# A change to a kernel

A Trainium2 kernel in raw Bass. Each change is traced through the code before it is run; then its result is given, and at the end why.

## The inputs

From the reference program:

~~~python
D_MODEL = 1024
BATCH = 1
SEQ = 1024
DEPTH = 1
DEC_BATCH = 8
DEC_SEQ = 8
PAST_LEN = 8192
PAGE_SIZE = 128
N_META = 16
H_R = 8
HD_R = 64
C_R = H_R * HD_R
D_W_LORA = 64
D_A_LORA = 64
D_G_LORA = 128
P_R = 3 * C_R + D_W_LORA + D_A_LORA + D_G_LORA
LNX_EPS = 64e-5
H_A = 8
H_KV = 4
HD_A = 64
C_A = H_A * HD_A
C_KV = H_KV * HD_A
H_IDX = 8
D_IDX = 64
TOPK_MAX = 256
P_A = C_A + 2 * C_KV + H_IDX * D_IDX + H_IDX + D_IDX
ROPE_THETA = 500000.0
ROT_FRAC = 4
Q_BLOCK = 128
P_G = 2 * D_MODEL
N_IN = P_R + P_A + P_G
D_FF = ((8 * D_MODEL // 3 + 127) // 128) * 128
CONV_W = 3
RMS_EPS = 1e-6
kernel_name = 'hybrid_rwkv7_dsa_step'
~~~

The reference program's inputs, by name, type and shape:

~~~text
x_prompt: float32 [1, 1024, 1024]
x_sample: float32 [8, 8, 1024]
cache_k: float32 [1, 640, 128, 4, 64]
cache_v: float32 [1, 640, 128, 4, 64]
cache_kidx: float32 [1, 640, 128, 64]
state_rwkv: float32 [1, 8, 8, 64, 64]
state_rwkv_shift: float32 [1, 8, 1792]
state_ffn_conv: float32 [1, 8, 2, 2816]
page_table: int32 [8, 64]
meta_tokens: float32 [16, 1024]
norm1_g: float32 [1, 1024]
w_in: float32 [1, 1024, 5448]
rwkv_mu: float32 [1, 1792]
rwkv_w0: float32 [1, 512]
rwkv_w_w2: float32 [1, 64, 512]
rwkv_a0: float32 [1, 512]
rwkv_w_a2: float32 [1, 64, 512]
rwkv_w_g2: float32 [1, 128, 512]
rwkv_k_k: float32 [1, 512]
rwkv_k_a: float32 [1, 512]
rwkv_r_k: float32 [1, 8, 64]
rwkv_lnx_g: float32 [1, 512]
rwkv_lnx_b: float32 [1, 512]
w_br_rwkv: float32 [1, 512, 1024]
w_br_attn: float32 [1, 512, 1024]
w_out: float32 [1, 1024, 1024]
norm2_g: float32 [1, 1024]
w_up: float32 [1, 1024, 5632]
conv_w: float32 [1, 3, 2816]
conv_b: float32 [1, 2816]
w_down: float32 [1, 2816, 1024]
final_norm_g: float32 [1024]
~~~

## The kernel

This version passes the check below. Parts that the changes do not touch are left out, as marked.

~~~python
import concourse.bass as bass
from concourse import mybir
from contextlib import ExitStack
F32 = mybir.dt.float32
I32 = mybir.dt.int32
U32 = mybir.dt.uint32
ALU = mybir.AluOpType
ACT = mybir.ActivationFunctionType
AX = mybir.AxisListType
D = 1024
KD = D // 128
N_META, SEQ = 16, 1024
TP = N_META + SEQ
NSEQ, QS = 8, 8
TS = NSEQ * QS
R = TP + TS
BLOCKS = [(r, min(128, R - r)) for r in range(0, R, 128)]
NB = len(BLOCKS)
EPS = 1e-6
HD = 64
P_R, P_A = 1792, 1608
CQ, CK, CQI, CKI, CV, CWI = 0, 512, 768, 1280, 1344, 1600
PAST, PAGE, NPAGES, NPOOL = 8192, 128, 64, 640
TOPK = 256
# ... lines 25 to 140 stand in the diff
                        pe.transpose(PT[:, 4 + j, 0:n], H[0:n, b % 2, CQI + 128 * j:CQI + 128 * j + 128],
                                     ident[0:n, 0:n])
                    for j in range(2):
# ... lines 144 to 168 stand in the diff
                    c, s = (cs[0:n, b, j:j + 1, :].to_broadcast([n, 21, 8]) for j in range(2))
                    dve.tensor_tensor(t[0:n, 0], x1, c, ALU.mult)
                    dve.tensor_tensor(t[0:n, 1], x2, s, ALU.mult)
                    dve.tensor_tensor(t[0:n, 2], x2, c, ALU.mult)
                    dve.tensor_tensor(t[0:n, 3], x1, s, ALU.mult)
                    dve.drain()
                    dve.tensor_tensor(x1, t[0:n, 0], t[0:n, 1], ALU.subtract)
# ... lines 176 to 188 stand in the diff
    QB = [(i, min(128, TP - 128 * i), min(128 * (i + 1), TP)) for i in (8, 7, 6, 5, 4, 3, 2, 1, 0)]
    chunks = lambda m: [(c, min(512, m - c)) for c in range(0, m, 512)]
    SEL = [j for j, (_, _, m) in enumerate(QB) if m > TOPK]
    NS = len(SEL)
    NT = P_R // 128
    NU = 3 * (NT + 2 * D // 128)
    with ExitStack() as sc:
        sc.enter_context(nc.cleanup_on_exit())
        def sb(name, shape, dt=F32):
            return sc.enter_context(nc.sbuf_tensor(f"dp_{name}", shape, dt))
        NR = 6
        RL = sb("RL", [128, NR, 512])
        SCORE = sb("SCORE", [128, sum(x for _, _, x in QB)])
        EQ, CUM, ones = (sb(n, [128, TP]) for n in ("EQ", "CUM", "ones"))
# ... lines 203 to 211 left out
        W = sb("W", [128, 2, KD, 256])
# ... lines 213 to 217 left out
        PS = sc.enter_context(nc.psum_tensor("dp_PS", [128, 8, 512], F32))
        PTB = [PS[:, x].rearrange("p (e n) -> p e n", e=4) for x in (4, 6)]
        PO = PS[:, 5]
        names = ("small_in", "later_in", "dotted", "rectified", "weighted", "scored", "peaked", "expd", "normed", "tiled",
                 "untiled", "summed", "placed", "zeroed", "padded", "turned",
# ... lines 223 to 230 stand in the diff
        NH = len(HEADS)
        size = lambda u: (QB[HEADS[u][0]][2], 128 if u == 0 else QB[HEADS[u][0]][1])
        pieces = lambda j: [(c, w, h) for c, w in chunks(QB[j][2]) for h in (range(8) if j else (None,))]
        ORDER = [SEL[1], SEL[0]] + SEL[2:]
        dots0 = {j: sum(len(pieces(x)) for x in ORDER[:ORDER.index(j)]) for j in SEL}
        first_col = [sum(x for _, _, x in QB[:j]) for j in range(NQ)]
# ... lines 237 to 248 left out
        bank = lambda f: PS[:, (4, 6)[f % 2]] if f < AHEAD else PS[:, 7]
# ... lines 250 to 256 left out
        with nc.Block() as block:
            @block.sync
            def _(sp):
                def load(p):
                    if p >= 2:
                        sp.wait_ge(product, 6 * (p - 1))
                    sp.dma_start(W[:, p % 2], I["w_rw"][:, p]).then_inc(w_in[p % 2], 16)
                def sends(u):
# ... lines 265 to 267 left out
                    if j == 2 and t >= NT:
                        sp.wait_ge(copied, u + 1)
                        sp.dma_start(gates[t - NT], PX[:, t % 2, 0:R]).then_inc(gate_out[t % 2], 16)
                    if j == 2 and t < NT:
                        sp.wait_ge(mixed, t + 1)
                        sp.dma_start(PM_dram[t], PMT[:, t % 2]).then_inc(pm_out[t % 2], 16)
                def send_rows(j):
                    i, n, m = QB[j]
# ... lines 276 to 288 stand in the diff
                                     allow_slow_non_contiguous=True).then_inc(early_in, 16)
                for v in range(AHEAD):
                    sends(v)
                for x, team in enumerate(teams):
# ... lines 293 to 296 left out
                        send_rows(j - 1)
                send_rows(NQ - 1)
                for i in range(2):
# ... lines 300 to 305 stand in the diff
            @block.tensor
            def _(pe):
                def unit(f, first=0, end=KD):
                    t, j = f // 3, f % 3
                    if first == 0 and f % 6 == 0:
                        pe.wait_ge(w_in[t // 2 % 2], 16 * (t // 4 + 1))
                    if first == 0 and f >= 2:
                        pe.wait_ge(copied, f - 1 if f < AHEAD else f)
# ... lines 314 to 319 left out
                def dot(j, p):
# ... lines 321 to 330 left out
                    pe.matmul(PS[0:n, dots % 4, 0:w], T["QIT"][a:a + HD, h // 2, 128 * i:128 * i + n],
                              T["KIT"][a:a + HD, c:c + w], start=True, stop=True).then_inc(dotted, 1)
                def gather(p):
                    c, w, _ = pieces(0)[p]
                    dots = dots0[0] + p
                    pe.wait_ge(rectified, dots + 1)
                    pe.wait_ge(turned, 2)
# ... lines 338 to 341 left out
                def scores(x):
                    team = teams[x]
                    j, first = HEADS[team[0]]
# ... lines 345 to 361 left out
                def tile_up(u):
                    m, n = size(u)
                    tiles = tile0[u]
                    pe.wait_ge(normed, u + 1)
                    for t, k in groups(m):
                        if tiles >= 2:
                            pe.wait_ge(untiled, tiles - 1)
# ... lines 369 to 372 left out
                        last.then_inc(tiled, 1)
                        tiles += 1
                def values(team):
                    j, first = HEADS[team[0]]
# ... lines 377 to 387 left out
                    last.then_inc(summed, len(team))
                def packed_values():
# ... lines 390 to 399 left out
                    last.then_inc(summed, 1)
                for d, (j, p) in enumerate(all_pieces):
                    if d == 4:
                        pe.wait_ge(padded, 1)
                        pe.transpose(PS[:, 5, 0:16], WD[:, :], ident[0:16, 0:16]).then_inc(turned, 1)
# ... lines 405 to 413 left out
                pe.wait_ge(copied, AHEAD)
# ... lines 415 to 435 left out
            def _(act):
                def evacuate(u):
# ... lines 438 to 441 left out
                    if j == 0:
                        if t >= 2:
                            act.wait_ge(mixed, min(t - 1, NT))
                        if t >= NT + 2:
                            act.wait_ge(gate_out[t % 2], 16 * ((t - NT) // 2))
                        if 2 <= t < NT:
                            act.wait_ge(pm_out[t % 2], 16 * (t // 2))
# ... lines 449 to 463 left out
                    act.drain().then_inc(copied, 1)
                def rectify(j, p):
# ... lines 466 to 473 left out
                    act.activation(RL[0:n, dots % NR, 0:w], PS[0:n, dots % 4, 0:w], ACT.Relu).then_inc(rectified, 1)
                def exponential(u):
                    m, n = size(u)
                    act.wait_ge(peaked, u + 1)
                    act.activation(P[0:n, u % 4, 0:m], P[0:n, u % 4, 0:m], ACT.Exp,
                                   bias=npeak[0:n, u % 4:u % 4 + 1], scale=HD ** -0.5,
                                   accum_out=den[0:n, u % 4:u % 4 + 1])
                    act.drain().then_inc(expd, 1)
                def untile(u):
                    m, n = size(u)
                    if u >= 2:
                        act.wait_ge(summed, u - 1)
                    for b, (t, k) in enumerate(groups(m)):
                        act.wait_ge(tiled, tile0[u] + b + 1)
# ... lines 488 to 495 left out
                def place(j):
                    i, n, m = QB[j]
                    act.wait_ge(summed, 8 * j + 1)
                    if j >= 2:
                        act.wait_ge(ya_out[j % 2], 16 * (j // 2))
# ... lines 501 to 527 left out
            def _(pool):
                for i in range(2):
                    pool.memset(PX[:, i, 0:1], 0.0)
                pool.drain().then_inc(zeroed, 1)
                for t in range(NT):
                    px, pm = PX[:, t % 2], PMT[:, t % 2]
                    seqs = px[:, 1 + TP:].rearrange("p (b q) -> p b q", q=9)
                    later_rows = pm[:, TP:R].rearrange("p (b q) -> p b q", q=8)
                    pool.wait_ge(copied, 3 * t + 3)
                    pool.tensor_tensor(pm[:, 0:TP], pm[:, 0:TP], px[:, 0:TP], ALU.add)
                    pool.tensor_tensor(later_rows, later_rows, seqs[:, :, 0:8], ALU.add)
                    pool.drain().then_inc(mixed, 1)
                pool.wait_ge(masked, 1)
                for h in range(8):
                    pool.dma_start(P[16 * h:16 * h + 16, 3, :], SCORE[0:16, 0:TP]).then_inc(spread, 16)
            @block.vector
            def _(dve):
# ... lines 545 to 550 left out
                def weigh(j, p):
# ... lines 552 to 558 left out
                    else:
                        dve.wait_ge(rectified, dots + 1)
                        rl, wi = RL[0:n, dots % NR, 0:w], T["WI"][0:n, i, h:h + 1]
# ... lines 562 to 573 left out
                def tally(values, op, result):
                    for x, j in enumerate(SEL):
                        i, n, m = QB[j]
                        dve.tensor_scalar(EQ[0:n, 0:m], scored_of(j), values(n, x), None, op, ALU.add,
                                          accum_out=result[0:n, x:x + 1])
# ... lines 579 to 633 left out
                        dve.tensor_copy(index[half, :, y, :], T["QIT"][half, :, 1024:TP])
# ... lines 635 to 639 left out
                def peak_of(u):
# ... lines 641 to 646 left out
                    dve.tensor_tensor_reduce(out=P[0:n, s, 0:m], in0=scores_of(u)[0:n, 0:m], in1=mask,
                                             scale=1.0, scalar=-3.4e38, op0=ALU.add, op1=ALU.max,
                                             accum_out=peak[0:n, s:s + 1])
# ... lines 650 to 694 left out
def sample_scores(nc, I, E, low, PM_dram, SC, ident):
    NR = 4 * 4
    with ExitStack() as sc:
# ... lines 698 to 702 left out
        KT = sb("KT", [128, 2, 64, 128])
        RL = sb("RL", [128, 8, 512])
# ... lines 705 to 710 left out
        PS = sc.enter_context(nc.psum_tensor("ss_PS", [128, 4, 512], F32))
        PW = sc.enter_context(nc.psum_tensor("ss_PW", [128, 2, 512], F32))
# ... lines 713 to 721 left out
            def _(sp):
                for dst, src in ((low["wa2"][0:64, :], I["w_w2"]), (low["wa2"][64:128, :], I["w_a2"]),
                                 (low["vec"][:, 0:4, :], I["rvec"][:, 0:4, :]), (low["vec"][:, 5, :], I["rvec"][:, 4, :]),
                                 (low["vec"][:, 6, :], I["lnb"])):
                    sp.dma_start(dst, src).then_inc(low_in, 16)
                sp.wait_ge(woven, 4)
                sp.dma_start(low["PML"][:, :, :], PM_dram.rearrange("t p n -> p t n")[:, 12:14]).then_inc(low_in, 16)
                sp.wait_ge(own_placed, 1)
                for p in range(4):
                    sp.dma_start(SC[64 + 16 * p:64 + 16 * p + 16, HALF - QS:HALF],
                                 SCQ[32 * p:32 * p + 16, :]).then_inc(own_sent, 16)
                for p in range(4):
                    sp.wait_ge(placed, 4 * p + 4)
                    for t in range(4):
                        rows = SCT[32 * t:32 * t + 16, p % 2].rearrange("p r n -> p (r n)")
                        early, late = SC[16 * p:16 * p + 16, :], SC[64 + 16 * p:64 + 16 * p + 16, :]
                        if t < 2:
                            sp.dma_start(early[:, 2048 * t:2048 * t + 2048], rows).then_inc(sent[p % 2], 16)
                        elif t == 2:
                            sp.dma_start(early[:, 4096:HALF], rows[:, 0:HALF - 4096]).then_inc(sent[p % 2], 16)
                            sp.dma_start(late[:, 0:6144 - HALF], rows[:, HALF - 4096:]).then_inc(sent[p % 2], 16)
                        else:
                            sp.dma_start(late[:, 6144 - HALF:PAST - HALF], rows).then_inc(sent[p % 2], 16)
                sp.wait_ge(own_sent, 64)
                for i in range(2):
                    sp.wait_ge(sent[i], 2 * 80)
            @block.gpsimd
            def _(pool):
                for b in range(NSEQ):
                    if b >= 2:
                        pool.wait_ge(woven, b - 1)
                    pool.indirect_dma_start(
                        out=KX[:, b % 2, :], out_offset=None, in_=I["cache_kidx"],
                        in_offset=bass.IndirectOffsetOnAxis(ap=E["idx"][:, b:b + 1], axis=0)
                    ).then_inc(kx_in[b % 2], 16)
            @block.scalar
            def _(act):
                def weave(p):
                    for s in range(2):
                        act.wait_ge(kx_in[s], 16 * (p + 1))
                        if p >= 2:
                            act.wait_ge(turned, 16 * (p - 1))
                        act.activation(KXI[:, p % 2, :, s, :], KX[:, s, :].rearrange("p (o d) -> p o d", d=HD),
                                       ACT.Copy).then_inc(woven, 1)
                act.wait_ge(own_dotted, 1)
                act.activation(RLQ[:, :, :], PS[:, 0, 0:4 * QS].rearrange("p (a q) -> p a q", a=4),
                               ACT.Relu).then_inc(own_rectified, 1)
                weave(0)
                weave(1)
                for c in range(4 * NR):
                    act.wait_ge(dotted, c // 2 + 1)
                    if c >= 8:
                        act.wait_ge(weighted, c // 4 - 1)
                    act.activation(RL[:, c % 8, :], PS[:, c % 4, :], ACT.Relu).then_inc(rectified, 1)
                    if c % 16 == 7 and c // 16 < 2:
                        weave(c // 16 + 2)
                act.wait_ge(low_in, 96)
                act.activation(low["PML"][0:64, 0, :], low["PML"][0:64, 0, :], ACT.Tanh)
                act.activation(low["PML"][:, 1, :], low["PML"][:, 1, :], ACT.Sigmoid)
# ... lines 781 to 795 left out
                def turn(g):
                    p = g // 16
                    if g % 16 == 0:
                        pe.wait_ge(woven, 2 * p + 2)
                    if g >= 2:
                        pe.wait_ge(evacuated, g - 1)
                    for o in range(4):
                        last = pe.transpose(PK[:, g % 2, o, :],
                                            KXI[:, p % 2, 4 * (g % 16) + o, :, :].rearrange("p s d -> p (s d)"), ident[:, :])
                    last.then_inc(turned, 1)
# ... lines 806 to 870 left out
def rwkv_factors(nc, I, PM_dram, PM, low, F, PL):
# ... lines 872 to 876 left out
    with ExitStack() as sc:
# ... lines 878 to 883 left out
        ones = sb("ones", [128, 128])
# ... lines 885 to 890 left out
        PW, PA, PG = (W0, W1), (A0, A1), (G0, G1)
# ... lines 892 to 899 left out
        with nc.Block() as block:
            @block.sync
            def _(sp):
                rows = PM_dram.rearrange("t p n -> p t n")
                for dst, src in ((keep[:, :], I["keep"]), (hsum[:, :, :], I["hsum32"]), (hback[:, :, :], I["hback32"]),
                                 (g2[:, :], I["w_g2"]), (ones[:, :], I["ones_pair"])):
                    sp.dma_start(dst, src).then_inc(small_in, 16)
                sp.dma_start(PM[:, 4:8], rows[:, 4:8]).then_inc(k_in, 16)
                sp.dma_start(PM[:, 0:4], rows[:, 0:4]).then_inc(r_in, 16)
                sp.dma_start(PM[:, 8:12], rows[:, 8:12]).then_inc(v_in, 16)
# ... lines 910 to 991 left out
            def _(dve):
# ... lines 993 to 1026 left out
                for u in range(NV):
                    j, c, cols, w = at(u)
                    A, B = F["A"][:, c, cols], F["B"][:, c, cols]
# ... lines 1030 to 1050 left out
def rwkv_chunks(nc, I, PM, F, PL, s_out, ss_out, yr_dram, ident):
    with ExitStack() as sc:
# ... lines 1053 to 1074 left out
        G0, G1, C0, C1 = (sc.enter_context(nc.psum_tensor(f"rc_P{i}", [128, 512], F32)) for i in range(4))
# ... lines 1076 to 1082 left out
        (small_in, started, padded, gram, g_dve, g_act, w1_done, w1_read, wt_read, u_done, u_read, y_done, y_read,
         s_done, s_read, spread, ss_done, ss_read, ss_new, sent, ss_in, mean_done, centred, squared, var_done, var_read,
         deviated, rooted, back_done, gated, yr_ready) = (nc.alloc_semaphore(name=f"rc_{n}") for n in names)
# ... lines 1086 to 1101 left out
        before = lambda c: sum(levels(x) for x in range(c % 2, c, 2))
# ... lines 1103 to 1117 left out
            def _(sp):
                for dst, src in ((masks[:, :, :], I["masks"]), (seqm[:, :], I["seqm"]),
                                 (lng[:, :], I["lng"]), (pairs[:, :], I["ones_pair"]),
                                 (hsum[:, :, :], I["hsum"]), (hback[:, :, :], I["hback"])):
                    sp.dma_start(dst, src).then_inc(small_in, 16)
                sp.dma_start(SS[:, :, :, :], I["state"]).then_inc(ss_in, 16)
                sp.wait_ge(ss_new, 4)
                sp.dma_start(ss_out, SS[:, :, :, :]).then_inc(sent, 16)
                for b in range(LASTB):
                    c, w = YC[b]
                    sp.wait_ge(yr_ready, b + 1)
                    sp.dma_start(yr_dram[:, :, c:c + w], F["G"][:, :, c:c + w]).then_inc(sent, 16)
                sp.wait_ge(s_read, 17)
                sp.dma_start(s_out, ST[:, :, :]).then_inc(sent, 16)
                c, w = YC[LASTB]
                sp.wait_ge(yr_ready, LASTB + 1)
                sp.dma_start(yr_dram[:, :, c:c + w], F["G"][:, :, c:c + w]).then_inc(sent, 16)
                sp.wait_ge(sent, 16 * 7)
            @block.gpsimd
            def _(pool):
                pool.memset(ST[:, :], 0.0)
                pool.drain().then_inc(started, 1)
                pool.memset(XP[:, :], 0.0)
                pool.drain()
                r, w = row0(SHORT), width(SHORT)
                for i, src in enumerate((PM[:, 0:4], PM[:, 12:16], F["B"], PM[:, 4:8], PM[:, 8:12])):
                    pool.tensor_copy(XP[:, i, :, 0:w], src[:, :, r:r + w])
                pool.drain().then_inc(padded, 1)
# ... lines 1146 to 1556 left out
def tail(nc, I, S, SC_dram, gates, yr_dram, ya_dram, v_out, conv_out, y, ident):
    W = 368
    PW = TP - 2 * W
    HALF_F = NF // 2
    with ExitStack() as sc:
# ... lines 1562 to 1580 left out
        T = sb("T", [128, 2, 3, W + 2])
# ... lines 1582 to 1591 left out
        ones = sb("ones", [128, 128])
# ... lines 1593 to 1629 left out
        wm_in, g_in, xr_in, wu_in, wd_in, kv_in, y_out = (
            [nc.alloc_semaphore(name=f"tl_{n}{i}") for i in range(k)]
            for n, k in (("wm_in", 2), ("g_in", 4), ("xr_in", 2), ("wu_in", 2), ("wd_in", 3), ("kv_in", 4),
                         ("y_out", 2)))
# ... lines 1634 to 1641 left out
        use = {k: n for n, k in enumerate(order)}
        bank = lambda *k: RB[use[k] % 3]
# ... lines 1644 to 1647 left out
        with nc.Block() as block:
# ... lines 1649 to 1923 left out
            def _(act):
                def square(i):
                    n, t = i // KD, i % KD
                    if n < BY_PE and i >= 2:
                        act.wait_ge(sq_used, i - 1)
                    if n >= BY_PE and t == 0:
                        act.wait_ge(sq_used, sq_before(n))
                    if n >= BY_PE and t >= 3:
                        act.wait_ge(totalled, (LAST - 1) * (n - BY_PE) + t - 2)
                    act.wait_ge(x1_done, i + 1)
                    to = TOTAL[:, :] if n >= BY_PE and t == 0 else SQ[:, t % 2, :]
                    act.activation(to, X1[:, t, :], ACT.Square).then_inc(squared, 1)
                def root(n):
# ... lines 1937 to 1939 left out
                    act.activation(RS[:, :], PSUM_S[:, 0:W], ACT.Sqrt, bias=eps[:, 0:1],
                                   scale=1.0 / D).then_inc(rooted, 1)
# ... lines 1942 to 1993 left out
                def slot(s):
# ... lines 1995 to 2001 left out
                    if s >= 2 and s % 2 == 0 and s < 34:
# ... lines 2003 to 2006 left out
                        act.activation(P[:, h % 2, :], PSS[:, 0:NK], ACT.Exp, bias=st[:, h % 2, 1:2],
                                       scale=HD ** -0.5, accum_out=st[:, h % 2, 2:3])
# ... lines 2009 to 2053 left out
            def _(pool):
# ... lines 2055 to 2086 left out
            def _(dve):
# ... lines 2088 to 2136 left out
                def scale(n):
                    dve.wait_ge(rooted, n + 1)
                    dve.reciprocal(RS[:, :], RS[:, :])
                    dve.drain()
                    if n and n % 2 == 0:
                        dve.wait_ge(turned, 3 * n)
# ... lines 2143 to 2145 left out
                def lists():
# ... lines 2147 to 2160 left out
                    dve.wait_ge(spread, 32)
# ... lines 2162 to 2207 left out
                def slot(s):
# ... lines 2209 to 2226 left out
                    if s >= 4 and s % 2 == 0:
                        h = (s - 4) // 2
                        dve.wait_ge(summed, h + 1)
# ... lines 2230 to 2241 left out
                for g in range(3):
# ... lines 2243 to 2274 left out
                    if g >= 1:
                        first = BY_POOL if g == 1 else 0
# ... lines 2277 to 2302 left out
def program(nc, I, O, stop=99):
    ctx = ExitStack()
    with ctx:
        def sb(name, shape, dt=F32):
            return ctx.enter_context(nc.sbuf_tensor(name, shape, dt))
        def scratch(name, shape):
            return nc.dram_tensor(name, shape, F32).ap()
        ident = sb("ident", [128, 128])
        S = {"qT": scratch("qT", (128, 4, TS)), "kT": scratch("kT", (128, 2, TS)),
             "wi": scratch("wi", (TS, 8))}
        PM_dram = scratch("PM_dram", (P_R // 128, 128, R))
# ... lines 2314 to 2320 stand in the diff
            E = {"QB": se("QB", [128, 4, 64]), "KQ": se("KQ", [128, TS]), "wcol": se("wcol", [128, 4]),
                 "sel": se("sel", [128, 2, 32]), "pt": se("pt", [128, 8], I32), "half": se("half", [128, 1]),
                 "idx": se("idx", [128, 8], I32)}
            with ExitStack() as hold:
                def sh(name, shape):
                    return hold.enter_context(nc.sbuf_tensor(name, shape, F32))
# ... lines 2327 to 2339 stand in the diff
            with ExitStack() as hold:
                def sr(name, shape):
                    return hold.enter_context(nc.sbuf_tensor(name, shape, F32))
                early = sr("early", [128, 3 * 4 * R])
                F = {n: early[:, 4 * R * i:4 * R * i + 4 * R].rearrange("p (c r) -> p c r", c=4)
                     for i, n in enumerate(("B", "G", "RKK"))}
                PM = sr("PM", [128, 16, R])
                F["A"] = PM[:, 12:16]
                PL = sr("PL", [128, 4, 25])
# ... lines 2349 to 2362 stand in the diff
    half = HD // 8
    inv = f(500000.0) ** (-np.arange(half, dtype=f) / half)
    pos = np.concatenate([np.arange(TP), np.tile(PAST + np.arange(QS), NSEQ)]).astype(f)
    angle = pos[:, None] * inv.astype(f)[None, :]
    def by_block(a):
        out = np.zeros((NB * 128, half), f)
        out[:R] = a
        return out.reshape(NB, 128, half).transpose(1, 0, 2)
# ... lines 2371 to 2400 left out
def laid_out(a):
# ... lines 2402 to 2404 left out
    tiled = lambda w: w.reshape(-1, 128, w.shape[1]).transpose(1, 0, 2)
    dsa = a["w_in"][0][:, P_R:P_R + P_A]
    q = dsa[:, 0:512].reshape(D, 2, 2, 2, HD).transpose(0, 1, 3, 2, 4).reshape(D, 512)
    dsa = np.concatenate([q, dsa[:, 512:768], dsa[:, 1024:1536], dsa[:, 1544:1608], dsa[:, 768:1024],
                          dsa[:, 1536:1544]], 1)
    tiles = lambda w: w.reshape(-1, 128, w.shape[1] // 128, 128).transpose(1, 2, 0, 3)
    attn = a["w_br_attn"][0].reshape(2, 2, 2, HD, D).transpose(0, 2, 1, 3, 4).reshape(512, D)
    wb = np.stack([tiles(a["w_br_rwkv"][0]), tiles(attn)], 2)
    wu = np.stack([tiles(a["w_up"][0][:, :DFF]), tiles(a["w_up"][0][:, DFF:])], 3)
    x = np.concatenate([a["meta_tokens"], a["x_prompt"][0], a["x_sample"].reshape(TS, D)])
    vecs = [a[n][0].reshape(-1) for n in ("rwkv_w0", "rwkv_a0", "rwkv_k_k", "rwkv_k_a", "rwkv_r_k")]
    return {
        "x": x,
# ... lines 2418 to 2424 stand in the diff
        "cache_kidx": a["cache_kidx"].reshape(NPOOL * 2, PAGE // 2 * HD),
        "cache_kv": np.concatenate([a[n].reshape(NPOOL * PAGE, 256) for n in ("cache_k", "cache_v")], 1),
        "pt_half": pt[:, np.arange(128) // 2].T, "pt_query": np.repeat(pt, QS, 0),
        "mu": col(a["rwkv_mu"][0], 14),
        "shift": a["state_rwkv_shift"][0].reshape(NSEQ, 14, 128).transpose(2, 1, 0),
        "rvec": np.stack([col(v, 4) for v in vecs], 1),
        "lng": col(a["rwkv_lnx_g"][0], 4), "lnb": col(a["rwkv_lnx_b"][0], 4),
        "state": a["state_rwkv"][0].reshape(NSEQ, 4, 2, 64, 64).transpose(2, 4, 1, 0, 3).reshape(128, 4, NSEQ, 64),
# ... lines 2433 to 2435 left out
_OUTS = {"y": (R, D), "k": (R, 256), "v": (R, 256), "ki": (R, 64), "shift": (128, 14, 1 + NSEQ),
         "state_p": (128, 4, 64), "state_s": (128, 4, NSEQ, 64), "conv": (128, NF, 1 + NSEQ, 2)}
def kernel(**inputs):
# ... lines 2439 to 2451 left out
    y, k, v, ki, shift, sp, ss, conv = (np.asarray(got[f"out_{n}"]) for n in _OUTS)
    shift = shift.transpose(2, 1, 0).reshape(1 + NSEQ, P_R)
    sp = sp.reshape(2, 64, 4, 64).transpose(2, 0, 3, 1).reshape(1, 1, 8, 64, 64)
    ss = ss.reshape(2, 64, 4, NSEQ, 64).transpose(3, 2, 0, 4, 1).reshape(1, NSEQ, 8, 64, 64)
# ... lines 2456 to 2464 left out
~~~

## The check

Each version is built for the chip and then run in the instruction-level simulator with its race detector on. The run must end, and the outputs must be finite and agree with the reference within bounds. A version can fail by a data race, a semaphore race, a deadlock, NaN or inf, wrong values, a read of memory that it has not written, or a refusal by the build. The simulator fills memory that was never written with NaN and refuses most reads of bytes that still belong to an earlier tile.

## Change 1, to the kernel above

~~~diff
--- before.py
+++ after.py
@@ -25,116 +25,90 @@
 BIG = 1e30
 LOW, TAKEN = -3.0e38, -3.3e38
 DFF = 2816
-def norm(nc, ctx, K, tag, x, gain, xT, ident, ahead=()):
+def project_attention(nc, I, xT, ident, T, k_out, v_out, ki_out, S):
+    NC4 = P_A // 4
+    HALF_K = KD // 2
+    PIECES = [(0, 128), (128, 512), (512, R)]
     with ExitStack() as sc:
         sc.enter_context(nc.cleanup_on_exit())
-        X = sc.enter_context(nc.sbuf_tensor(f"{tag}_X", [128, 3, D], F32))
-        junk = sc.enter_context(nc.sbuf_tensor(f"{tag}_junk", [128, D], F32))
-        ss = sc.enter_context(nc.sbuf_tensor(f"{tag}_ss", [128, NB], F32))
-        mhalf = sc.enter_context(nc.sbuf_tensor(f"{tag}_mhalf", [128, 1], F32))
-        rs = sc.enter_context(nc.sbuf_tensor(f"{tag}_rs", [128, NB], F32))
-        g = sc.enter_context(nc.sbuf_tensor(f"{tag}_g", [128, KD], F32))
-        PS = sc.enter_context(nc.psum_tensor(f"{tag}_PS", [128, 2, KD, 128], F32))
-        loaded = [nc.alloc_semaphore(name=f"{tag}_loaded{i}") for i in range(3)]
-        g_in, summed, rooted, scaled, turned, stored = (
-            nc.alloc_semaphore(name=f"{tag}_{n}")
-            for n in ("g_in", "summed", "rooted", "scaled", "turned", "stored"))
+        W = sc.enter_context(nc.sbuf_tensor("pa_W", [128, 4, KD, NC4], F32))
+        X = sc.enter_context(nc.sbuf_tensor("pa_X", [128, 3, D], F32))
+        junk = sc.enter_context(nc.sbuf_tensor("pa_junk", [128, D], F32))
+        ss = sc.enter_context(nc.sbuf_tensor("pa_ss", [128, NB], F32))
+        rs = sc.enter_context(nc.sbuf_tensor("pa_rs", [128, NB], F32))
+        mhalf = sc.enter_context(nc.sbuf_tensor("pa_mhalf", [128, 1], F32))
+        ones = sc.enter_context(nc.sbuf_tensor("pa_ones", [128, 128], F32))
+        diag = sc.enter_context(nc.sbuf_tensor("pa_diag", [128, 2, 128], F32))
+        g = sc.enter_context(nc.sbuf_tensor("pa_g", [128, KD], F32))
+        H = sc.enter_context(nc.sbuf_tensor("pa_H", [128, 2, P_A], F32))
+        KID = sc.enter_context(nc.sbuf_tensor("pa_KID", [128, 2, 128], F32))
+        cs = sc.enter_context(nc.sbuf_tensor("pa_cs", [128, NB, 2, 8], F32))
+        t = sc.enter_context(nc.sbuf_tensor("pa_t", [128, 4, 21, 8], F32))
+        PG = sc.enter_context(nc.psum_tensor("pa_PG", [128, 4, 512], F32))
+        PT = sc.enter_context(nc.psum_tensor("pa_PT", [128, 12, 128], F32))
+        PR = sc.enter_context(nc.psum_tensor("pa_PR", [128, 512], F32))
+        written, loaded, w_in, x_in = (
+            [nc.alloc_semaphore(name=f"pa_{n}{i}") for i in range(k)]
+            for n, k in (("written", 2), ("loaded", 3), ("w_in", 5), ("x_in", 3)))
+        (g_in, ident_in, cs_in, gained, summed, rooted, gemm_done, copied, roped, turned, stored, spread,
+         levelled) = (
+            nc.alloc_semaphore(name=f"pa_{n}")
+            for n in ("g_in", "ident_in", "cs_in", "gained", "summed", "rooted", "gemm_done", "copied", "roped",
+                      "turned", "stored", "spread", "levelled"))
         with nc.Block() as block:
             @block.sync
             def _(sp):
-                sp.dma_start(g[:, :], gain.rearrange("(k p) -> p k", p=128),
+                def load_rows(b):
+                    r, n = BLOCKS[b]
+                    sp.dma_start(X[0:n, b % 3, :], I["x"][r:r + n, :]).then_inc(loaded[b % 3], 16)
+                def load_turned(i):
+                    lo, hi = PIECES[i]
+                    sp.dma_start(xT[:, :, lo:hi], I["xt"][:, :, lo:hi]).then_inc(x_in[i], 16)
+                sp.dma_start(g[:, :], I["norm1_g"].rearrange("(k p) -> p k", p=128),
                              allow_slow_non_contiguous=True).then_inc(g_in, 16)
+                load_turned(0)
+                for i in range(2):
+                    ks = slice(HALF_K * i, HALF_K * i + HALF_K)
+                    sp.dma_start(W[:, 0, ks, :], I["w_dsa"][:, 0, ks, :]).then_inc(w_in[i], 16)
+                load_rows(0)
+                sp.dma_start(W[:, 1], I["w_dsa"][:, 1]).then_inc(w_in[2], 16)
+                sp.dma_start(W[:, 2], I["w_dsa"][:, 2]).then_inc(w_in[3], 16)
+                load_rows(1)
+                sp.dma_start(W[:, 3], I["w_dsa"][:, 3]).then_inc(w_in[4], 16)
+                load_turned(1)
+                for j, c in enumerate((I["cos"], I["sin"])):
+                    sp.dma_start(cs[:, :, j, :], c).then_inc(cs_in, 16)
+                sp.dma_start(ident[:, :], I["ident"]).then_inc(ident_in, 16)
+                load_rows(2)
+                load_turned(2)
                 for b, (r, n) in enumerate(BLOCKS):
-                    if b >= 3:
-                        sp.wait_ge(turned, b - 2)
-                    sp.dma_start(X[0:n, b % 3, :], x[r:r + n, :]).then_inc(loaded[b % 3], 16)
-                    if 2 <= b and ahead:
-                        dst, src, arrived = ahead[b - 2]
-                        sp.dma_start(dst, src).then_inc(arrived, 16)
-                for dst, src, arrived in ahead[NB - 2:]:
-                    sp.dma_start(dst, src).then_inc(arrived, 16)
-            @block.scalar
-            def _(act):
-                for b, (r, n) in enumerate(BLOCKS):
-                    act.wait_ge(loaded[b % 3], 16 * (b // 3 + 1))
-                    act.activation(junk[0:n, :], X[0:n, b % 3, :], ACT.Square,
-                                   accum_out=ss[0:n, b:b + 1]).then_inc(summed, 1)
-                    act.drain()
+                    if b + 3 < NB:
+                        sp.wait_ge(summed, b + 1)
+                        load_rows(b + 3)
+                    sp.wait_ge(roped, b + 1)
+                    for dst, c, w in ((k_out, CK, 256), (v_out, CV, 256), (ki_out, CKI, 64)):
+                        sp.dma_start(dst[r:r + n, :], H[0:n, b % 2, c:c + w]).then_inc(written[b % 2], 16)
+                for i in range(2):
+                    sp.wait_ge(written[i], 48 * ((NB + 1 - i) // 2))
             @block.gpsimd
             def _(pool):
                 pool.memset(mhalf[:, :], -0.5)
+                pool.memset(ones[:, :], 1.0)
                 for b, (r, n) in enumerate(BLOCKS):
                     pool.wait_ge(summed, b + 1)
                     pool.tensor_scalar(rs[0:n, b:b + 1], ss[0:n, b:b + 1], 1.0 / D, EPS, ALU.mult, ALU.add)
                     pool.drain()
                     pool.tensor_tensor(rs[0:n, b:b + 1], rs[0:n, b:b + 1], mhalf[0:n, :],
                                        ALU.pow).then_inc(rooted, 1)
-            @block.vector
-            def _(dve):
-                dve.wait_ge(g_in, 16)
-                for b, (r, n) in enumerate(BLOCKS):
-                    dve.wait_ge(rooted, b + 1)
-                    dve.tensor_scalar(X[0:n, b % 3, :], X[0:n, b % 3, :], rs[0:n, b:b + 1], None,
-                                      ALU.mult).then_inc(scaled, 1)
-                    dve.wait_ge(turned, b + 1)
-                    dve.tensor_tensor(xT[:, :, r:r + n], PS[:, b % 2, :, 0:n],
-                                      g[:, :].rearrange("p (k a) -> p k a", a=1).to_broadcast([128, KD, n]),
-                                      ALU.mult).then_inc(stored, 1)
             @block.tensor
             def _(pe):
-                for b, (r, n) in enumerate(BLOCKS):
-                    pe.wait_ge(scaled, b + 1)
-                    if b >= 2:
-                        pe.wait_ge(stored, b - 1)
-                    for k in range(KD):
-                        last = pe.transpose(PS[:, b % 2, k, 0:n], X[0:n, b % 3, 128 * k:128 * k + 128],
-                                            ident[0:n, 0:n])
-                    last.then_inc(turned, 1)
-def dsa_project(nc, W, w_loaded, cos, sin, xT, ident, T, k_out, v_out, ki_out, S):
-    NC4 = P_A // 4
-    with ExitStack() as sc:
-        sc.enter_context(nc.cleanup_on_exit())
-        H = sc.enter_context(nc.sbuf_tensor("pa_H", [128, 2, P_A], F32))
-        KID = sc.enter_context(nc.sbuf_tensor("pa_KID", [128, 2, 128], F32))
-        cs = sc.enter_context(nc.sbuf_tensor("pa_cs", [128, NB, 2, 8], F32))
-        t = sc.enter_context(nc.sbuf_tensor("pa_t", [128, 4, 21, 8], F32))
-        PG = sc.enter_context(nc.psum_tensor("pa_PG", [128, 4, 512], F32))
-        PT = sc.enter_context(nc.psum_tensor("pa_PT", [128, 12, 128], F32))
-        written = [nc.alloc_semaphore(name=f"pa_written{i}") for i in range(2)]
-        cs_in, gemm_done, copied, roped, turned, stored, spilled = (
-            nc.alloc_semaphore(name=f"pa_{n}")
-            for n in ("cs_in", "gemm_done", "copied", "roped", "turned", "stored", "spilled"))
-        with nc.Block() as block:
-            @block.sync
-            def _(sp):
-                for j, c in enumerate((cos, sin)):
-                    sp.dma_start(cs[:, :, j, :], c).then_inc(cs_in, 16)
-                for b, (r, n) in enumerate(BLOCKS):
-                    sp.wait_ge(roped, b + 1)
-                    for dst, c, w in ((k_out, CK, 256), (v_out, CV, 256), (ki_out, CKI, 64)):
-                        sp.dma_start(dst[r:r + n, :], H[0:n, b % 2, c:c + w]).then_inc(written[b % 2], 16)
-                for i in range(2):
-                    sp.wait_ge(written[i], 48 * ((NB + 1 - i) // 2))
-                sp.wait_ge(stored, NB)
-                sp.dma_start(S["qT"], T["QT"][:, :, TP:R]).then_inc(spilled, 16)
-                sp.dma_start(S["kT"], T["KT"][:, :, TP:R]).then_inc(spilled, 16)
-                sp.dma_start(S["wi"], T["WI"][TP % 128:TP % 128 + TS, NB - 1, :]).then_inc(spilled, 16)
-                sp.wait_ge(spilled, 48)
-            @block.tensor
-            def _(pe):
-                for b, (r, n) in enumerate(BLOCKS):
-                    if b >= 1:
-                        pe.wait_ge(copied, 4 * b)
-                    for c in range(4):
-                        for k in range(KD):
-                            if b == 0 and c == 0:
-                                pe.wait_ge(w_loaded[k], 16)
-                            last = pe.matmul(PG[0:n, c, 0:NC4], xT[:, k, r:r + n],
-                                             W[:, k, NC4 * c:NC4 * c + NC4], start=k == 0, stop=k == KD - 1)
-                        last.then_inc(gemm_done, 1)
+                def turn(b):
+                    r, n = BLOCKS[b]
                     pe.wait_ge(roped, b + 1)
                     if b >= 1:
                         pe.wait_ge(stored, b)
+                    else:
+                        pe.wait_ge(ident_in, 16)
                     for j in range(4):
                         pe.transpose(PT[:, j, 0:n], H[0:n, b % 2, CQ + 128 * j:CQ + 128 * j + 128],
                                      ident[0:n, 0:n])
@@ -144,25 +118,67 @@
                         pe.transpose(PT[:, 8 + j, 0:n], H[0:n, b % 2, CK + 128 * j:CK + 128 * j + 128],
                                      ident[0:n, 0:n])
                     pe.transpose(PT[:, 10, 0:n], KID[0:n, b % 2, :], ident[0:n, 0:n]).then_inc(turned, 1)
+                    if b >= 1:
+                        pe.wait_ge(levelled, b)
+                    pe.matmul(PR[:, 0:n], ones[0:n, :], diag[0:n, b % 2, 0:n], start=True,
+                              stop=True).then_inc(spread, 1)
+                for b, (r, n) in enumerate(BLOCKS):
+                    for c in range(4):
+                        if b >= 1:
+                            pe.wait_ge(copied, 4 * (b - 1) + c + 1)
+                        if b == 0 and c:
+                            pe.wait_ge(w_in[c + 1], 16)
+                        for k in range(KD):
+                            if b == 0 and c == 0 and k % HALF_K == 0:
+                                pe.wait_ge(w_in[k // HALF_K], 16)
+                                pe.wait_ge(gained, k // HALF_K + 1)
+                            if c == 0 and k == 0 and r in (PIECES[1][0], PIECES[2][0]):
+                                pe.wait_ge(gained, 3 if r == PIECES[1][0] else 4)
+                            last = pe.matmul(PG[0:n, c, 0:NC4], xT[:, k, r:r + n], W[:, c, k, :],
+                                             start=k == 0, stop=k == KD - 1)
+                        last.then_inc(gemm_done, 1)
+                        if c == 0 and b >= 1:
+                            turn(b - 1)
+                turn(NB - 1)
             @block.scalar
             def _(act):
+                def square(b):
+                    r, n = BLOCKS[b]
+                    act.wait_ge(loaded[b % 3], 16 * (b // 3 + 1))
+                    act.activation(junk[0:n, :], X[0:n, b % 3, :], ACT.Square,
+                                   accum_out=ss[0:n, b:b + 1]).then_inc(summed, 1)
+                    act.drain()
+                def store(b):
+                    r, n = BLOCKS[b]
+                    act.wait_ge(turned, b + 1)
+                    act.activation(T["QT"][:, :, r:r + n], PT[:, 0:4, 0:n], ACT.Copy)
+                    act.activation(T["QIT"][:, :, r:r + n], PT[:, 4:8, 0:n], ACT.Copy)
+                    act.activation(T["KT"][:, :, r:r + n], PT[:, 8:10, 0:n], ACT.Copy)
+                    act.activation(T["KIT"][:, r:r + n], PT[:, 10, 0:n], ACT.Copy).then_inc(stored, 1)
+                square(0)
                 for b, (r, n) in enumerate(BLOCKS):
+                    act.wait_ge(rooted, b + 1)
                     if b >= 2:
                         act.wait_ge(turned, b - 1)
                         act.wait_ge(written[b % 2], 48 * (b // 2))
                     for c in range(4):
                         act.wait_ge(gemm_done, 4 * b + c + 1)
                         act.activation(H[0:n, b % 2, NC4 * c:NC4 * c + NC4], PG[0:n, c, 0:NC4],
-                                       ACT.Copy).then_inc(copied, 1)
-                    act.wait_ge(turned, b + 1)
-                    act.activation(T["QT"][:, :, r:r + n], PT[:, 0:4, 0:n], ACT.Copy)
-                    act.activation(T["QIT"][:, :, r:r + n], PT[:, 4:8, 0:n], ACT.Copy)
-                    act.activation(T["KT"][:, :, r:r + n], PT[:, 8:10, 0:n], ACT.Copy)
-                    act.activation(T["KIT"][:, r:r + n], PT[:, 10, 0:n], ACT.Copy).then_inc(stored, 1)
+                                       ACT.Copy, scale=rs[0:n, b:b + 1]).then_inc(copied, 1)
+                        if c == 0 and b >= 1:
+                            store(b - 1)
+                        if c == 1 and b + 1 < NB:
+                            square(b + 1)
+                store(NB - 1)
             @block.vector
             def _(dve):
-                dve.wait_ge(cs_in, 32)
-                for b, (r, n) in enumerate(BLOCKS):
+                def gain(i, k, n):
+                    lo, hi = PIECES[i]
+                    x = xT[:, k:k + n, lo:hi]
+                    dve.tensor_tensor(x, x, g[:, k:k + n].rearrange("p (k a) -> p k a", a=1).to_broadcast(
+                        [128, n, hi - lo]), ALU.mult).then_inc(gained, 1)
+                def rope(b):
+                    r, n = BLOCKS[b]
                     dve.wait_ge(copied, 4 * b + 4)
                     heads = H[0:n, b % 2, 0:CV].rearrange("p (h d) -> p h d", d=HD)
                     x1, x2 = heads[:, :, 0:8], heads[:, :, 8:16]
@@ -176,13 +192,37 @@
                     dve.tensor_tensor(x2, t[0:n, 2], t[0:n, 3], ALU.add)
                     dve.drain()
                     if b >= 2:
-                        dve.wait_ge(turned, b - 1)
+                        dve.wait_ge(spread, b - 1)
                     for j in range(2):
                         dve.tensor_copy(KID[0:n, b % 2, HD * j:HD * j + HD], H[0:n, b % 2, CKI:CKI + HD])
+                    dve.tensor_scalar(diag[0:n, b % 2, 0:n], ident[0:n, 0:n], rs[0:n, b:b + 1], None, ALU.mult)
                     dve.tensor_copy(T["V"][0:n, b, :], H[0:n, b % 2, CV:CV + 256])
                     dve.tensor_scalar(T["WI"][0:n, b, :], H[0:n, b % 2, CWI:CWI + 8], 8 ** -0.5 * HD ** -0.5,
-                                      None, ALU.mult).then_inc(roped, 1)
-                    dve.drain()
+                                      None, ALU.mult)
+                    dve.drain().then_inc(roped, 1)
+                def level(b):
+                    r, n = BLOCKS[b]
+                    dve.wait_ge(spread, b + 1)
+                    x = xT[:, :, r:r + n]
+                    dve.tensor_tensor(x, x, PR[:, 0:n].rearrange("p (a n) -> p a n", a=1).to_broadcast([128, KD, n]),
+                                      ALU.mult)
+                    dve.drain().then_inc(levelled, 1)
+                dve.wait_ge(g_in, 16)
+                dve.wait_ge(x_in[0], 16)
+                gain(0, 0, HALF_K)
+                gain(0, HALF_K, HALF_K)
+                dve.wait_ge(x_in[1], 16)
+                gain(1, 0, KD)
+                dve.wait_ge(cs_in, 32)
+                dve.wait_ge(ident_in, 16)
+                for b in range(NB):
+                    rope(b)
+                    if b == 0:
+                        dve.wait_ge(x_in[2], 16)
+                        gain(2, 0, KD)
+                    if b:
+                        level(b - 1)
+                level(NB - 1)
 CH = 64
 COLS = [(0, 368), (368, 368), (736, 368)]
 def prompt_and_project(nc, I, S, E, T, xT, ya_dram, PM_dram, shift_out, gates, ident):
@@ -223,8 +263,9 @@
                  "gathered", "masked", "spread", "early_in", "indexed", "product", "copied", "mixed", "sent")
         (small_in, later_in, dotted, rectified, weighted, scored, peaked, expd, normed, tiled, untiled, summed, placed,
          zeroed, padded, turned, gathered, masked, spread, early_in, indexed, product, copied, mixed, sent) = (nc.alloc_semaphore(name=f"dp_{n}") for n in names)
-        w_in, gate_out, pm_out, ya_out = (
-            [nc.alloc_semaphore(name=f"dp_{n}{i}") for i in range(2)] for n in ("w_in", "gate_out", "pm_out", "ya_out"))
+        w_in, gate_out, pm_out, ya_out, spilled = (
+            [nc.alloc_semaphore(name=f"dp_{n}{i}") for i in range(2)]
+            for n in ("w_in", "gate_out", "pm_out", "ya_out", "spilled"))
         groups = lambda m: [(t, min(4, -(-m // 128) - t)) for t in range(0, -(-m // 128), 4)]
         NQ = len(QB)
         HEADS = [(0, None)] + [(j, h) for j in range(1, NQ) for h in range(8)]
@@ -276,13 +317,17 @@
                     sp.wait_ge(placed, j + 1)
                     sp.dma_start(ya_dram[:, :, 128 * i:128 * i + n], YB[:, j % 2, :, 0:n]).then_inc(ya_out[j % 2], 16)
                 load(0)
+                sp.dma_start(S["wi"], T["WI"][TP % 128:TP % 128 + TS, NB - 1, :]).then_inc(spilled[0], 16)
                 sp.dma_start(later[:, :], I["later"]).then_inc(later_in, 16)
                 sp.dma_start(mu[:, :], I["mu"]).then_inc(small_in, 16)
                 sp.dma_start(sh[:, :, :], I["shift"]).then_inc(small_in, 16)
                 load(1)
                 for dst, src in ((E["pt"], I["pt_half"]), (E["half"], I["half"]), (E["sel"], I["sel"])):
                     sp.dma_start(dst[...], src).then_inc(early_in, 16)
+                for name, tile in (("qT", T["QT"]), ("kT", T["KT"])):
+                    sp.dma_start(S[name], tile[:, :, TP:R]).then_inc(spilled[1], 16)
                 wi = S["wi"].rearrange("(p s q) h -> s h q p", s=2, q=8)
+                sp.wait_ge(spilled[0], 16)
                 for s in range(2):
                     for h in range(8):
                         sp.dma_start(E["wcol"][64 * s + 8 * h:64 * s + 8 * h + 8, :], wi[s, h],
@@ -300,6 +345,7 @@
                     sp.wait_ge(gate_out[i], 16 * 8)
                     sp.wait_ge(pm_out[i], 16 * 7)
                     sp.wait_ge(ya_out[i], 16 * ((NQ + 1 - i) // 2))
+                sp.wait_ge(spilled[1], 32)
                 sp.dma_start(shift_out, SH[:, :, :]).then_inc(sent, 16)
                 sp.wait_ge(sent, 16)
                 sp.wait_ge(indexed, 1)
@@ -2314,7 +2360,6 @@
         yr_dram, ya_dram = scratch("yr_dram", (128, 4, R)), scratch("ya_dram", (128, 4, TP))
         SC = scratch("SC_dram", (128, HALF))
         gates = scratch("gates", (2 * D // 128, 128, R))
-        copy(nc, I["ident"], ident[:, :], "ident_in")
         with ExitStack() as soon:
             def se(name, shape, dt=F32):
                 return soon.enter_context(nc.sbuf_tensor(name, shape, dt))
@@ -2327,13 +2372,7 @@
                 T = {"QT": sh("QT", [128, 4, R]), "QIT": sh("QIT", [128, 4, R]), "KT": sh("KT", [128, 2, R]),
                      "KIT": sh("KIT", [128, R]), "V": sh("V", [128, NB, 256]), "WI": sh("WI", [128, NB, 8])}
                 xT = sh("xT", [128, KD, R])
-                with ExitStack() as first:
-                    W = first.enter_context(nc.sbuf_tensor("pa_W", [128, KD, P_A], F32))
-                    w_loaded = [nc.alloc_semaphore(name=f"pa_w_loaded{k}") for k in range(KD)]
-                    norm(nc, first, KD, "n1", I["x"], I["norm1_g"], xT, ident,
-                         [(W[:, k, :], I["w_dsa"][:, k, :], w_loaded[k]) for k in range(KD)])
-                    dsa_project(nc, W, w_loaded, I["cos"], I["sin"], xT, ident, T,
-                                O["k"], O["v"], O["ki"], S)
+                project_attention(nc, I, xT, ident, T, O["k"], O["v"], O["ki"], S)
                 prompt_and_project(nc, I, S, E, T, xT, ya_dram, PM_dram, O["shift"], gates, ident)
             low = {"PML": se("PML", [128, 2, R]), "wa2": se("wa2", [128, 512]), "vec": se("vec", [128, 7, 4])}
             sample_scores(nc, I, E, low, PM_dram, SC, ident)
@@ -2349,14 +2388,6 @@
                 rwkv_factors(nc, I, PM_dram, PM, low, F, PL)
                 rwkv_chunks(nc, I, PM, F, PL, O["state_p"], O["state_s"], yr_dram, ident)
         tail(nc, I, S, SC, gates, yr_dram, ya_dram, O["v"], O["conv"], O["y"], ident)
-def copy(nc, t, o, name):
-    with nc.cleanup_on_exit():
-        d = nc.alloc_semaphore(name=name)
-        with nc.Block() as block:
-            @block.sync
-            def _(sp):
-                sp.dma_start(o, t).then_inc(d, 16)
-                sp.wait_ge(d, 16)
 def shape_constants():
     import numpy as np
     f = np.float32
@@ -2418,7 +2449,7 @@
         "norm1_g": a["norm1_g"][0], "gains": np.stack([col(a["norm2_g"][0], 8), col(a["final_norm_g"], 8)], 1),
         "w_rw": np.concatenate([tiled(a["w_in"][0][:, c:c + 256])[:, None] for c in
                                 [256 * p for p in range(7)] + [P_R + P_A + 256 * p for p in range(8)]], 1),
-        "w_dsa": tiled(dsa), "wb": wb.reshape(128, 8, 1024), "wo": tiles(a["w_out"][0]).reshape(128, 8, 1024),
+        "w_dsa": tiled(dsa).reshape(128, 8, 4, P_A // 4).transpose(0, 2, 1, 3), "wb": wb.reshape(128, 8, 1024), "wo": tiles(a["w_out"][0]).reshape(128, 8, 1024),
         "wu": wu.reshape(128, NF, 2048), "wd": tiles(a["w_down"][0]).reshape(128, 8, NF * 128),
         "xt": tiled(x.T),
         "w_w2": a["rwkv_w_w2"][0], "w_a2": a["rwkv_w_a2"][0], "w_g2": a["rwkv_w_g2"][0],
~~~

### Trace

Step 1. Hunks in order.
- Hunks 1 to 3 merge `norm` and `dsa_project` into `project_attention`. SBUF: W, X, junk, ss, rs, mhalf, ones, diag, g, H, KID, cs, t. PSUM: PG, PT and a new PR. There are 26 semaphores. Raw transposed x is loaded into xT, scaled by g in place (`gain`), used by the GEMM, then scaled by rs (`level`).
- The `spilled` hunks move the S["wi"], S["qT"] and S["kT"] stores into `prompt_and_project`.
- Program hunks drop `copy` of ident and the old calls. The host hunk lays w_dsa out as (128, 4, 8, 402).

Step 2. Space. PG is 4 x 2 KiB, PT is 12 x 512 B = 6 KiB, PR is 2 KiB: 16 KiB in all, exactly the eight banks the Trainium skill gives per partition in its PSUM page. PT fills banks 4 to 6 and PR bank 7. In SBUF, W 51456 + X 12288 + H 12864 + junk 4096 + the small ones (about 6 KB) is about 87 KB; T is 58080 and xT 35328. With ident and E that is near 182 KB, far from 208 KiB.

Step 3. Layouts. `tiled(dsa)` is (128, 8, 1608); the reshape and transpose give [p, c, k, 402], and `W[:, c, k, :]` reads that chunk. `I["xt"]` is `tiled(x.T)`, so (128, 8, 1104), matching xT. BLOCKS has nine entries, the last (1024, 80). PIECES start at 0, 128 and 512, all block starts.

Step 4. First trip on the PE. Block 0, c=0 waits `w_in[0]` and `gained` 1 at k=0, `w_in[1]` and `gained` 2 at k=4; c=1..3 wait `w_in[2]` to `w_in[4]`. The loads increment exactly those. `gain(0, 0, 4)` and `gain(0, 4, 4)` make 1 and 2, `gain(1, 0, 8)` makes 3, `gain(2, 0, 8)` makes 4. Block 1 (r=128) waits 3, block 4 (r=512) waits 4. Each gain waits its own `x_in[i]`. No xT byte is read before its load and gain.

Step 5. Can the interleave deadlock? ACT: `square(0)`, `rooted` 1, four copies, with `square(1)` after c=1. DVE after the gains: `rope(0)` on `copied` 4. PE block 1: c=0 needs `copied` 1, then `turn(0)` needs `roped` 1 and `ident_in`. It gives `turned` 1 and `spread` 1. ACT block 1 waits `rooted` 2 (square(1) is already done), copies c=0, then `store(0)` on `turned` 1.

Middle trip, b=4: PE c=0 needs `copied` 13 and `gained` 4, which follows rope(0) and is long past. `turn(3)` needs `roped` 4, `stored` 3 (store(2), in ACT's block 3), and `levelled` 3, that is `level(2)`, which DVE issues after `rope(3)` and which needs `spread` 3 from turn(2). All precede turn(3). `rope(4)` needs `copied` 20, whose c=1..3 GEMMs follow turn(3); then `spread` 3. ACT's wait `written[0]` 96 comes from blocks 0 and 2.

Last: `turn(8)` needs `roped` 9, `stored` 8, `levelled` 8; `level(7)` follows rope(8). Then `store(8)` and `level(8)` finish. The order has no cycle.

Step 6. SP within that order. At b it waits `summed` b+1 before loading row block b+3, then `roped` b+1. `square(b)` runs in ACT's block b-1, so neither depends on a later send. X slot 0 is refilled by block 3 only after square(0). At b=5 block 8 is loaded, and the guard stops there. The final waits are 48 x 5 and 48 x 4, matching five even and four odd blocks.

Step 7. Does `level(b)` overwrite xT while the GEMM still reads it? It waits `spread` b+1, from the matmul at the end of turn(b), issued after all four chunks of block b. The TensorE page of the Trainium skill says matmuls complete in program order, so those reads are over. Blocks b+1 onward read other columns. Gain-to-level dependencies on DVE have rope's drains between them: gain(2) precedes rope(1), level(4) follows rope(5). `level(0)` writes columns 0 to 127 while the third piece's DMA, already awaited, covers 512 onward.

Step 8. PSUM hand-offs. PG bank c of block b is rewritten after `copied` 4(b-1)+c+1. PT is rewritten after `stored` b, whose increment sits on the fourth ACT copy of a strict FIFO; its first read waits `turned`. PR is rewritten after `levelled` b, raised by a drain. ACT reading PT or PG, DVE reading PR and PE writing elsewhere fall in distinct banks. `level` takes one PSUM input and one SBUF input, and the output is the same pattern as the SBUF input.

Step 9. Reused SBUF. H[b%2] is rewritten after `turned` b-1 (transposes of block b-2) and the `written` count; DVE's reads of it precede `roped`, which precedes `turned`. KID and diag for b are rewritten after `spread` b-1, the last reader of diag b-2, which also follows KID's transpose. The old wait on `turned` alone would not have covered diag. The `roped` increment is now on the drain, so diag, KID, V and WI have landed.

Step 10. Who writes the new operands? `ones` is memset by GpSimd ahead of a drain and `rooted`; ACT waits `rooted`, then `copied` leads to rope, then PE. rs reaches DVE by the same chain. ident: DVE waits `ident_in` before rope, PE at turn(0). The ss column is written before `summed`. No removed block leaves an unwaited use of ident in the printed lines.

Step 11. Arithmetic. H becomes rs times sum(x g w), the old product with rs pulled out, since rs is per row and rows are PG's partitions. Copy with `scale=rs[0:n, b:b + 1]` is a legal [P, 1] scale per the ScalarE page, `scale * in + bias`. PR[m, q] = sum over p of ones[p, m] diag[p, q] = rs[q] on all 128 partitions, with K = 80 in the last block, so xT ends as x g rs. All n columns of diag's n rows are written, zeros included. The broadcast over KD has the same form as `cs` to [n, 21, 8].

Step 12. Moved spills. `S["wi"]` is stored from rows 16 to 79 of block 8; `sp.wait_ge(spilled[0], 16)` stands before the `wcol` loads that read it. qT and kT share `spilled[1]`, waited only at 32 and only at the end, so no partial count is trusted. Their readers in printed code do not appear before that wait; lines 300 to 305 stand partly in the diff, but other omitted lines, such as tail's, cannot be checked. T is filled by the block before. `early_in` keeps its count, as the spills do not increment it.

Step 13. Weighing. No fault is found. The riskiest new access is the in-place `level` write to xT beneath the GEMM's reads, closed by `dve.wait_ge(spread, b + 1)`. Next is PR's reuse, closed by `pe.wait_ge(levelled, b)`. What remains is omitted lines that might use S["qT"] early or the removed helpers. The forecast is a pass.

Verdict before the run: it passes the check (chance of passing: 88 in 100).

### Result

The version passed the check. It also gave the right result on a Trainium2 chip.

## Why change 1 passed

A near version failed with a data race:

~~~text
PsumBankConflict: PSUM bank conflict (core 0): PE WRITE(pa_PR) and the earlier DVE READ(pa_PR) both use PSUM bank 7, partitions 0-31, and nothing orders them: the earlier instruction is DVE instruction #27 and engine PE is only synchronized with DVE instructions through #26.
Prior Instruction I-826 : DVE TensorTensor wait:S[pa_spread]>=1 out=[dt.float32@xT_set:[[8832, 128], [1104, 8], [1, 128]]] in=[dt.float32@xT_set:[[8832, 128], [1104, 8], [1, 128]], dt.float32@pa_PR_set:[[512, 128], [0, 8], [1, 128]]] op=AluOpType.mult 
[cut]
~~~

From that version to this one:

~~~diff
--- before.py
+++ after.py
@@ -51,8 +51,9 @@
             [nc.alloc_semaphore(name=f"pa_{n}{i}") for i in range(k)]
             for n, k in (("written", 2), ("loaded", 3), ("w_in", 5), ("x_in", 3)))
-        (g_in, ident_in, cs_in, gained, summed, rooted, gemm_done, copied, roped, turned, stored, spread) = (
+        (g_in, ident_in, cs_in, gained, summed, rooted, gemm_done, copied, roped, turned, stored, spread,
+         levelled) = (
             nc.alloc_semaphore(name=f"pa_{n}")
             for n in ("g_in", "ident_in", "cs_in", "gained", "summed", "rooted", "gemm_done", "copied", "roped",
-                      "turned", "stored", "spread"))
+                      "turned", "stored", "spread", "levelled"))
         with nc.Block() as block:
             @block.sync
@@ -118,4 +119,6 @@
                                      ident[0:n, 0:n])
                     pe.transpose(PT[:, 10, 0:n], KID[0:n, b % 2, :], ident[0:n, 0:n]).then_inc(turned, 1)
+                    if b >= 1:
+                        pe.wait_ge(levelled, b)
                     pe.matmul(PR[:, 0:n], ones[0:n, :], diag[0:n, b % 2, 0:n], start=True,
                               stop=True).then_inc(spread, 1)
@@ -204,5 +207,5 @@
                     dve.tensor_tensor(x, x, PR[:, 0:n].rearrange("p (a n) -> p a n", a=1).to_broadcast([128, KD, n]),
                                       ALU.mult)
-                    dve.drain()
+                    dve.drain().then_inc(levelled, 1)
                 dve.wait_ge(g_in, 16)
                 dve.wait_ge(x_in[0], 16)
~~~

The easiest place to break is `PR`, one PSUM tile that every block shares. `turn(b)` writes it with a PE matmul, and `level(b)` reads it on the DVE under `dve.wait_ge(spread, b + 1)`. That wait orders write before read. The next write must also follow the previous read. `turn(1)` waits `roped` 2, which `rope(1)` raises before `level(0)` is issued, so that wait covers nothing of the read. In the passing version `dve.drain().then_inc(levelled, 1)` ends each `level`, and `pe.wait_ge(levelled, b)` precedes the `PR` matmul for b >= 1.

The near version lacked both lines and the semaphore. Its message names a PE write of `pa_PR` against DVE instruction #27, a TensorTensor waiting `S[pa_spread]>=1`: the read in `level(0)`. The later write is therefore likely the one in `turn(1)`. The count fits. Leaving drains out, three gains, eleven instructions of `rope(0)`, the third piece's gain and eleven of `rope(1)` make 26, so "only synchronized with DVE instructions through #26" is the `roped` 2 edge.

The deciding rule is in the message: two engines must not use one PSUM bank and quadrant with nothing to order them; the PSUM page of the Trainium skill gives the chip's side, that two engines must not be on one bank and quadrant at once. The near version on a chip: not run.

The trace in hindsight. The forecast was right. Step 8 decided it, with "PR is rewritten after `levelled` b, raised by a drain", and step 13 ranked that reuse second among the risks; the near version failed there. One clause is false: step 12 says that lines 300 to 305 stand partly in the diff, and the hunk that begins at line 300 prints all six of them. Nothing in the forecast hung on it. Recounted: 26 semaphores, 16 KiB of PSUM, 58080 bytes for T, `written` 48 x 5 and 48 x 4, and `turn(3)` needing `levelled` 3 from `level(2)`, which follows `rope(3)`. Step 12 rested partly on left-out lines, namely whether any reader touches `S["qT"]` before the wait on `spilled[1]`; the pass settles that for the check, and the right result on the chip agrees.

To carry over. When a change makes one engine read a single PSUM tile that PE rewrites every block, check for a wait from that read back to the next write, and check that a semaphore PE already waits on is raised after the read and not before it.
